# A change to a kernel

A Trainium2 kernel in Tile. Each change is traced through the code before it is run; then its result is given, and at the end why.

## The inputs

From the reference program:

~~~python
D_MODEL = 1024
BATCH = 1
SEQ = 1024
DEPTH = 1
DEC_BATCH = 1
DEC_SEQ = 32
PAST_LEN = 128
CHUNK = 64
D_MIX = D_MODEL
CONV_DIM = D_MIX // 2
CONV_WIDTH = 3
N_HEADS = 8
HEAD_DIM = (D_MIX - CONV_DIM) // N_HEADS
N_KV_HEADS = 2
GROUP = N_HEADS // N_KV_HEADS
N_IDX_HEADS = 8
IDX_DIM = 64
TOPK_MAX = 256
N_BUCKETS = 32
REL_MAX_DIST = 128
D_FF = 4 * D_MODEL
Q_BLOCK = 128
ALPHA = (2 * DEPTH) ** 0.25
BETA = (8 * DEPTH) ** -0.25
LN_EPS = 1e-5
NEG = -1e30
SPLIT_SIZES = (CONV_DIM, CONV_DIM, CONV_DIM, N_HEADS * HEAD_DIM, N_KV_HEADS * HEAD_DIM,
               N_KV_HEADS * HEAD_DIM, N_IDX_HEADS * IDX_DIM, IDX_DIM, N_IDX_HEADS)
D_IN_PROJ = sum(SPLIT_SIZES)
kernel_name = "hybrid_conv_dsa_streaming_step"
_drawn_inputs = setup_inputs
def setup_inputs(seed: int = 0) -> dict:
    key = jax.random.key(seed)
    ks = jax.random.split(key, 20)
    f32 = jnp.float32
    nrm = lambda k, shape, s: jax.random.normal(k, shape, f32) * s
    return {
        "x_prompt": nrm(ks[0], (BATCH, SEQ, D_MODEL), 1.0),
        "x_sample": nrm(ks[1], (DEC_BATCH, DEC_SEQ, D_MODEL), 1.0),
        "cache_k": nrm(ks[2], (DEPTH, DEC_BATCH, PAST_LEN, N_KV_HEADS, HEAD_DIM), 1.0),
        "cache_v": nrm(ks[3], (DEPTH, DEC_BATCH, PAST_LEN, N_KV_HEADS, HEAD_DIM), 1.0),
        "cache_kidx": nrm(ks[4], (DEPTH, DEC_BATCH, PAST_LEN, IDX_DIM), 1.0),
        "state_conv": nrm(ks[5], (DEPTH, DEC_BATCH, CONV_WIDTH - 1, CONV_DIM), 1.0),
        "w_in": nrm(ks[6], (DEPTH, D_MODEL, D_IN_PROJ), D_MODEL ** -0.5),
        "conv_w": nrm(ks[7], (DEPTH, CONV_WIDTH, CONV_DIM), CONV_WIDTH ** -0.5),
        "w_o": nrm(ks[8], (DEPTH, D_MIX, D_MODEL), BETA * D_MIX ** -0.5),
        "ln1_g": 1.0 + nrm(ks[9], (DEPTH, D_MODEL), 0.02),
        "ln1_b": nrm(ks[10], (DEPTH, D_MODEL), 0.02),
        "w_ff1": nrm(ks[11], (DEPTH, D_MODEL, D_FF), D_MODEL ** -0.5),
        "w_ff2": nrm(ks[12], (DEPTH, D_FF, D_MODEL), BETA * D_FF ** -0.5),
        "ln2_g": 1.0 + nrm(ks[13], (DEPTH, D_MODEL), 0.02),
        "ln2_b": nrm(ks[14], (DEPTH, D_MODEL), 0.02),
        "rel_bias": nrm(ks[15], (N_BUCKETS, N_HEADS), 0.1),
    }
def setup_inputs(seed=0):
    import zlib
    import numpy as np
    out = dict(_drawn_inputs(seed))
    spreads = {}
    factors = {'ln1_g': 2.73, 'ln1_b': 2.764, 'ln2_g': 2.748, 'ln2_b': 2.873, 'rel_bias': 8.0}
    for name, (base, spread) in spreads.items():
        noise = np.random.default_rng([zlib.crc32(name.encode()), seed]).standard_normal(out[name].shape)
        drawn = base * np.exp(spread * noise) if base else spread * noise
        out[name] = __import__('jax').numpy.asarray(drawn.astype(out[name].dtype))
    for name, factor in factors.items():
        out[name] = (out[name] * factor).astype(out[name].dtype)
    return out
~~~

## The kernel

This version passes the check below. Parts that the changes do not touch are left out, as marked.

~~~python
import math
from contextlib import ExitStack
import numpy as np
import concourse.bass as bass
import concourse.tile as tile
from concourse import mybir
from concourse._compat import with_exitstack
F32 = mybir.dt.float32
F32R = mybir.dt.float32r
BF16 = mybir.dt.bfloat16
I32 = mybir.dt.int32
AF = mybir.ActivationFunctionType
OP = mybir.AluOpType
PSUM = bass.MemoryType.PSUM
DRAM = bass.MemoryType.DRAM
T, TP, TS, D = 1056, 1024, 32, 1024
KALL = 1184
CHUNKS = [(0, 384), (384, 384), (768, 288)]
H, Q = 528, 264
QUARTERS = [(792, Q), (528, Q), (264, Q), (0, Q)]
CLASSIC = (14, 30, 15, 31)
PAIRS = [(0, 1, 2, 3, 4), (5, 6, 7, 8, 9), (10, 11, 12, 13)]
IDX_CHUNKS = [(256, 384), (640, 416)]
Q_LO = 256
ALPHA = 2.0 ** 0.25
EPS = 1e-5
TB = 3
SB = 6
LB = 6
PB = 3
MMB, QKB, TRB, PVB = 1, 2, 3, 1
WB, RB = 3, 2
WB2, RB2, XR = 6, 3, 4
NEGP = -(2.0 ** 100)
LOWEST = -(2.0 ** 126)
BIG = 2.0 ** 127
KP = 160
PLAN = (
# ... lines 39 to 48 left out
MID = tuple("w00 w01 w02 x20 w03 w04 l10 l11 l12 x10 w05 w06 w07 l00 f00 f10 f01 l01 f11 l02 x00 tt "
            "f20 f30 f21 f31 f02 f12 f22 f32 f03 f13 f23 f33".split())
def native(t, g2, i0):
    return t == 7
E = mybir.EngineType
ORDERED = {E.DVE, E.Activation, E.Pool, E.PE, E.SP}
def f32(ap):
    return ap.bitcast(F32)
@with_exitstack
def hybrid_layer(ctx, tc, xT, win, wkw, wo, w1, w2, ckT, cv, ckiT, scT, cw, lnp, rb, cst, oh,
                 yT, kT_o, vT_o, kiT_o, pc_o, sc_o):
    nc = tc.nc
    V, S, G, PE = nc.vector, nc.scalar, nc.gpsimd, nc.tensor
    consts = ctx.enter_context(tc.tile_pool(name="consts", bufs=1))
    dram = ctx.enter_context(tc.tile_pool(name="dram", bufs=1, space=DRAM))
    big = ctx.enter_context(tc.tile_pool(name="big", bufs=1))
    area = big.tile([128, 8 * T], F32R, name="area")
    small = ctx.enter_context(tc.tile_pool(name="small", bufs=3))
    early = ExitStack()
    wp = early.enter_context(tc.tile_pool(name="wp", side="right", bufs=WB))
    scr = early.enter_context(tc.tile_pool(name="scr", side="right", bufs=1))
    def new_whl():
        return wp.tile([128, 2, 512], F32R, name="whl")
    def new_wraw():
        return wp.tile([128, 512], F32, name="wraw", bufs=RB)
    phase1 = ExitStack()
    ph = phase1.enter_context(tc.tile_pool(name="ph", bufs=1))
    proj_phase = ExitStack()
    pa = proj_phase.enter_context(tc.tile_pool(name="pa", bufs=1))
    psum = proj_phase.enter_context(tc.tile_pool(name="psum", bufs=1, space=PSUM))
    def mm_ps():
        return psum.tile([128, 512], F32, name="mm", bufs=3)
    def qk_ps():
        return psum.tile([128, 512], F32, name="qk", bufs=4)
    def tr_ps():
        return psum.tile([128, 512], F32, name="tr", bufs=1)
    def split(raw, hi, lo, lo_eng=None, hi_eng=None):
        if hi_eng is None:
            S.activation(hi, raw, AF.Copy)
        else:
            hi_eng.tensor_copy(hi, raw)
        (lo_eng or G).tensor_tensor(lo, raw, f32(hi), op=OP.subtract)
    def load_w(src, K, M):
        his, los = [], []
        for k0 in range(0, K, 4):
            hl = new_whl()
            hi, lo = hl[:, 0, :4 * M], hl[:, 1, :4 * M]
            raw = new_wraw()[:, :4 * M]
            nc.sync.dma_start(raw, src[:, k0 * M:(k0 + 4) * M])
            split(raw, hi, lo)
            for k in range(4):
                his.append(hi[:, k * M:(k + 1) * M])
                los.append(lo[:, k * M:(k + 1) * M])
        return his, los
    def dense(ps, wh, wl, xh, xl, cols):
        K = len(xh)
        for k in range(K):
            a, b = xh[k][:, cols], xl[k][:, cols]
            PE.matmul(ps, wh[k], a, start=(k == 0), stop=False)
            PE.matmul(ps, wh[k], b, start=False, stop=False)
            PE.matmul(ps, wl[k], a, start=False, stop=(k == K - 1))
    def part(o, i, n):
        return area[:, o + i * n:o + i * n + n]
    def tmp(shape, name, dt=F32, bufs=TB):
        n = int(np.prod(shape[1:]))
        t = pa.tile([128, 1200], dt, name=name, tag="t", bufs=bufs)
        v = t[:shape[0], :n]
        if len(shape) == 3:
            v = v.rearrange("p (a b) -> p a b", a=shape[1])
        return v
    def stg(shape, name, dt=F32):
        n = int(np.prod(shape[1:]))
        t = pa.tile([128, 384], dt, name=name, tag="g", bufs=SB)
        v = t[:shape[0], :n]
        if len(shape) == 3:
            v = v.rearrange("p (a b) -> p a b", a=shape[1])
        return v
    def slot(shape, name, dt=F32R):
        n = int(np.prod(shape[1:]))
        t = pa.tile([128, T], dt, name=name, tag="s", bufs=8)
        v = t[:shape[0], :n]
        if len(shape) == 3:
            v = v.rearrange("p (a b) -> p a b", a=shape[1])
        return v
    kih = tmp([128, KALL], "kih", F32R)
    kil = tmp([128, KALL], "kil", F32R)
    xt = [big.tile([128, 2, T], F32R, name=f"xh{i}", tag=f"big{i}") for i in range(4)]
# ... lines 136 to 139 left out
    def load_x(k, m, c0, n):
        raw = slot([128, m, n], "xraw", F32)
        nc.sync.dma_start(raw, xsrc[:, k:k + m, c0:c0 + n])
        split(raw, xt[k // 2][:, k % 2:k % 2 + m, c0:c0 + n], xl2[:, k:k + m, c0:c0 + n], lo_eng=V)
# ... lines 144 to 148 left out
    cs = consts.tile([128, 384], F32, name="cs")
    nc.sync.dma_start(cs, cst)
    ident, anti, ones = cs[:, 0:128], cs[:, 128:256], cs[:, 256:384]
    lnw = consts.tile([128, 4, 8], F32, name="lnw")
    nc.scalar.dma_start(lnw, lnp)
    cwt = consts.tile([128, 4, 3], F32, name="cwt")
    nc.scalar.dma_start(cwt, cw)
    eps = consts.tile([128, 1], F32, name="eps")
    V.memset(eps, EPS)
    antir = consts.tile([128, 128], F32R, name="antir")
# ... lines 159 to 162 left out
    def proj(src, M, chunks, evac, w=None):
        wh, wl = w or load_w(src, 8, M)
        for c0, n in chunks:
            ps = mm_ps()
            dense(ps[:M, :n], wh, wl, xh, xl, slice(c0, c0 + n))
            evac(ps, c0, n)
    def key_col(c0, n):
        if c0 + n > TP:
            m = TP - c0
            return [(0, m, KP + c0), (m, n - m, 128)]
        return [(0, n, KP + c0)]
    ckr = small.tile([64, 128], F32, name="ckr", bufs=1)
    nc.scalar.dma_start(ckr, ckiT)
    wi = consts.tile([128, 9, 8], F32, name="wi")
    def evac_kw(ps, c0, n):
        raw = stg([72, n], "kw_raw")
        V.tensor_copy(raw, ps[:72, :n])
        nc.sync.dma_start(kiT_o[:, c0:c0 + n], raw[:64])
        for t in range(max(2, c0 // 128), (c0 + n + 127) // 128):
            R = 128 if t < 8 else 32
# ... lines 183 to 196 left out
    def stack_evac(ps, n, even, odd):
        S.activation(even[0:64], ps[0:64, :n], AF.Copy, scale=0.125)
        S.activation(odd[64:128], ps[64:128, :n], AF.Copy, scale=0.125)
        V.scalar_tensor_tensor(even[64:128], ps[0:64, :n], 0.125, f32(even[0:64]), op0=OP.mult, op1=OP.subtract)
        V.scalar_tensor_tensor(odd[0:64], ps[64:128, :n], 0.125, f32(odd[64:128]), op0=OP.mult, op1=OP.subtract)
    qi = [slot([128, T - Q_LO], f"qi{h}") for h in range(8)]
    def index_queries(chunk):
        for j in range(4):
            def evac_qi(ps, c0, n, j=j):
                o = slice(c0 - Q_LO, c0 - Q_LO + n)
                stack_evac(ps, n, qi[2 * j][:, o], qi[2 * j + 1][:, o])
            proj(win[j], 128, [chunk], evac_qi)
    def key_chunks(N):
        c = (N + 511) // 512
        return [(i * (N // c), N // c) for i in range(c)]
    score = {}
    def scores(t):
        R, N, k0 = (128, (t + 1) * 128, KP) if t < 8 else (32, 160, 0)
        s = ph.tile([128, N], F32, name=f"s{t}")
# ... lines 216 to 235 left out
    rbt = small.tile([32, 8], F32, name="rbt", bufs=1)
# ... lines 237 to 241 left out
    far = small.tile([8, 1], F32, name="far", bufs=1)
# ... lines 243 to 245 left out
    vd = dram.tile([8, 384], F32, name="vd")
    nc.sync.dma_start(vd, vb)
    kh = [ph.tile([128, KALL], F32R, name=f"kh{g}") for g in range(2)]
    kl = [ph.tile([128, KALL], F32R, name=f"kl{g}") for g in range(2)]
    def key_split(src, kc, m):
        for g in range(2):
            a, b = slice(64 * g, 64 * g + 64), slice(64 - 64 * g, 128 - 64 * g)
            for p in (a, b):
                S.activation(kh[g][p, kc:kc + m], src[a], AF.Copy)
            V.tensor_tensor(kl[g][a, kc:kc + m], src[a], f32(kh[g][a, kc:kc + m]), op=OP.subtract)
            V.tensor_copy(kl[g][b, kc:kc + m], f32(kl[g][a, kc:kc + m]))
# ... lines 257 to 259 left out
    def evac_k(ps, c0, n):
        raw = stg([128, n], "k_raw")
        S.activation(raw, ps[:, :n], AF.Copy)
        nc.sync.dma_start(kT_o[:, c0:c0 + n], raw)
        for o, m, kc in key_col(c0, n):
            key_split(ps[:, o:o + m], kc, m)
    proj(win[4], 128, CHUNKS, evac_k)
    vv = ph.tile([128, 10, 256], F32R, name="vv")
    def v_split(src, i, R):
        v3 = src.rearrange("p (g d) -> p g d", g=2)
        hi = vv[:R, i].rearrange("p (g d) -> p g d", g=4)[:, 0:4:3, :]
        S.activation(hi, v3, AF.Copy)
        V.tensor_tensor(vv[:R, i, 64:192].rearrange("p (g d) -> p g d", g=2), v3, f32(hi), op=OP.subtract)
    def evac_v(ps, c0, n):
        raw = stg([128, n], "v_raw")
        S.activation(raw, ps[:, :n], AF.Copy)
        nc.sync.dma_start(vT_o[:, c0:c0 + n], raw)
        for o in range(0, n, 128):
            R = min(128, n - o)
            vt = tr_ps()
            PE.transpose(vt[:R, :128], raw[:, o:o + R], ident)
            i = (c0 + o) // 128
            v_split(vt[:R, :128], i if i < 8 else 9, R)
# ... lines 283 to 289 left out
        def evac_gc(ps, c0, n, gc=gc):
            gc[c0] = stg([128, n], "gc")
            S.activation(gc[c0], ps[:, :n], AF.Copy)
# ... lines 293 to 296 left out
        def evac_h(ps, c0, n, gc=gc, u=u):
            m = min(n, TP - c0)
            V.tensor_tensor(u[:, 2 + c0:2 + c0 + m], ps[:, :m], gc[c0][:, :m], op=OP.mult)
            if m < n:
                V.tensor_tensor(u[:, TP + 4:T + 4], ps[:, m:n], gc[c0][:, m:n], op=OP.mult)
# ... lines 302 to 307 left out
        def evac_gb(ps, c0, n, u=u, i=i, ch=ch, cl=cl):
            y = stg([128, n], "y")
            m = min(n, TP - c0)
            for o, w, uc in ([(0, m, c0)] if m == n else [(0, m, c0), (m, n - m, TP + 2)]):
                yo = y[:, o:o + w]
                S.activation(yo, u[:, uc:uc + w], AF.Copy, scale=cwt[:, i, 0:1])
                for tap in (1, 2):
                    to = stg([128, n], "tap")[:, o:o + w]
                    S.activation(to, u[:, uc + tap:uc + tap + w], AF.Copy, scale=cwt[:, i, tap:tap + 1])
                    G.tensor_tensor(yo, yo, to, op=OP.add)
            V.tensor_tensor(y, ps[:, :n], y, op=OP.mult)
            split(y, ch[:, c0:c0 + n], cl[:, c0:c0 + n])
        proj(win[8 + 3 * i], 128, CHUNKS, evac_gb)
    qd = dram.tile([8, 128, T], F32R, name="qd")
    for j in range(4):
        def evac_q(ps, c0, n, j=j):
            qe, qo = stg([128, n], "qe", F32R), stg([128, n], "qo", F32R)
            stack_evac(ps, n, qe, qo)
            nc.sync.dma_start(f32(qd[2 * j, :, c0:c0 + n]), f32(qe))
            nc.sync.dma_start(f32(qd[2 * j + 1, :, c0:c0 + n]), f32(qo))
# ... lines 328 to 332 left out
    z = [big.tile([128, 2, T], F32, name=f"z{i}", tag=f"big{i}") for i in range(4)]
    def w_o_conv(d, w, ch, cl, cols, chunk, xr):
        c0, n = chunk
        ps = mm_ps()
        dense(ps[:, :n], *w, ch, cl, cols)
        nc.scalar.dma_start(xr, xT[d * 128:d * 128 + 128, c0:c0 + n])
        V.scalar_tensor_tensor(z[d // 2][:, d % 2, c0:c0 + n], xr, ALPHA, ps[:, :n], op0=OP.mult, op1=OP.add)
# ... lines 340 to 343 left out
    def topk(ts, on_act):
        nb = len(ts)
        cand = small.tile([128, nb], I32, name="cand")
        cnt = small.tile([128, nb], F32, name="cnt")
        v = small.tile([128, nb], I32, name="v")
        dims = [(score[t], score[t].shape[0], score[t].shape[1], 256 if t < 8 else 40) for t in ts]
        V.memset(cnt, 0.0)
        def junk(R, N):
            return scr.tile([128, 768], F32, name="junka" if on_act else "junk").bitcast(BF16)[:R, :N]
        def scratch(R, n, name):
            return scr.tile([128, 768], F32, name=name)[:R, :n]
# ... lines 355 to 374 left out
        if on_act:
            up = small.tile([128, 2, nb], F32, name="up", bufs=1)
# ... lines 377 to 386 left out
            x = small.tile([128, nb], I32, name="x", bufs=1)
# ... lines 388 to 390 left out
        for i, (s, R, N, k) in enumerate(dims):
            th = f32(cand[:R, i:i + 1])
            V.tensor_scalar(junk(R, N), s, th, -float(k), op0=OP.is_gt, op1=OP.add, accum_out=cnt[:R, i:i + 1])
            lim = small.tile([128, 1], F32, name="lim", bufs=1)
            V.tensor_scalar(lim[:R], cnt[:R, i:i + 1], -NEGP, None, op0=OP.mult)
            prev = 0.0
            for c, n in key_chunks(N):
# ... lines 398 to 401 left out
                if c + n < N:
                    carry = small.tile([128, 1], F32, name="carry", bufs=1)
# ... lines 404 to 411 left out
    pb = phase1.enter_context(tc.tile_pool(name="pb", reuse_waits="tile", bufs=1))
    psums = ExitStack()
    psum_m = psums.enter_context(tc.tile_pool(name="psum_m", reuse_waits="tile", bufs=MMB, space=PSUM))
    psum_b = phase1.enter_context(tc.tile_pool(name="psum_b", reuse_waits="tile", bufs=1, space=PSUM))
    def mm_ps():
        return psum_m.tile([128, 512], F32, name="mm_b")
    def st_ps():
        return psum_m.tile([128, 512], F32, name="st_b", bufs=1)
    def qk_ps():
        return psum_b.tile([128, 512], F32, name="qk_b", bufs=QKB)
    def tr_ps():
        return psum_b.tile([128, 512], F32, name="tr_b", bufs=TRB)
    qs_, ao_, done = {}, {}, {}
    def load_q(t, g):
        R = 128 if t < 8 else 32
        qs_[t, g] = pb.tile([128, 4, R], F32R, name="q", bufs=3)
        G.dma_start(qs_[t, g], qd[4 * g:4 * g + 4, :, t * 128:t * 128 + R].rearrange("h p t -> p h t"))
    def pv_ps():
        return psum_b.tile([128, 512], F32, name="pv_b", bufs=PVB)
    hh, hl = [], []
    for g in range(2):
        hh.append(pb.tile([128, 4, 256], F32R, name=f"hh{g}"))
        hl.append(pb.tile([128, 4, 256], F32R, name=f"hl{g}"))
        hr = pb.tile([128, 4, 256], F32, name="hr", tag="pt", bufs=PB)
# ... lines 436 to 440 left out
    edge = consts.tile([128, 256], F32, name="edge")
# ... lines 442 to 444 left out
    def at_part(chunk, lo):
        c0, n = chunk
        o = at_o[c0] + 4 * n * lo
        return area[:, o:o + 4 * n].rearrange("p (k t) -> p k t", k=4)
    def att_softmax(t, g2):
# ... lines 450 to 457 left out
        mx = small.tile([128, 2, 2], F32, name="mx")
        ls = []
        for i in range(2):
            L = pb.tile([128, 1024], F32, name="L", tag="L", bufs=LB)[:R, :N]
# ... lines 462 to 476 left out
        nm = small.tile([128, 2], F32, name="nm")
# ... lines 478 to 482 left out
        sm = small.tile([128, 2], F32, name="sm")
        for h in range(2):
            S.activation(ls[h], ls[h], AF.Exp, bias=nm[:R, h:h + 1], accum_out=sm[:R, h:h + 1])
        rs = small.tile([128, 2], F32, name="rs")
# ... lines 487 to 490 left out
    def att_values(t, g2, ls):
        R = 128 if t < 8 else 32
        kts = list(range(t + 1)) if t < 8 else [8, 9]
        g, q0 = g2 // 2, t * 128
        if g2 == 0:
            ao_[t] = pb.tile([128, 4, 128], F32, name="ao")
        ao = ao_[t]
        pv = pv_ps()
        for i0 in range(0, len(kts), 2):
            pair = kts[i0:i0 + 2]
            ps = tr_ps()
            for i, kt in enumerate(pair):
                K = 128 if kt < 9 else 32
# ... lines 504 to 506 left out
            pt = pb.tile([128, 2, 512], F32R, name="pt", tag="pt", bufs=PB)
# ... lines 508 to 514 left out
            for i, kt in enumerate(pair):
                K = 128 if kt < 9 else 32
# ... lines 517 to 532 left out
    def w_o_attn(d, c0, n, w=None):
        wh, wl = w or load_w(wo[d][:, 512:1024], 4, 128)
        ps = mm_ps()
        hi, lo = at_part((c0, n), 0), at_part((c0, n), 1)
        dense(ps[:, :n], wh, wl, [hi[:, k] for k in range(4)], [lo[:, k] for k in range(4)], slice(0, n))
        zs = z[d // 2][:, d % 2, c0:c0 + n]
        V.tensor_tensor(zs, ps[:, :n], zs, op=OP.add)
    def wide(name, n):
        return scr.tile([128, 768], F32, name=name).rearrange("p (a b) -> p a b", a=2)[:, :, :n]
    def ln_mean(c0, n, add_eng):
        cols = slice(c0, c0 + n)
        s1 = wide("junk", n)
        for i in range(1, 4):
            add_eng.tensor_tensor(s1, z[0][:, :, cols] if i == 1 else s1, z[i][:, :, cols], op=OP.add)
        mean = st_ps()
        for a in range(2):
            PE.matmul(mean[:, :n], ones, s1[:, a], start=(a == 0), stop=(a == 1))
        return mean
# ... lines 551 to 566 left out
    def ln_scale(c0, n, which, var):
        rstd = scr.tile([128, 384], F32, name="rstd")
        S.activation(rstd[:, :n], var[:, :n], AF.Sqrt, bias=eps)
        V.reciprocal(rstd[:, :n], rstd[:, :n])
        for j in range(8):
            zj = z[j // 2][:, j % 2, c0:c0 + n]
            V.scalar_tensor_tensor(zj, zj, lnw[:, 2 * which, j:j + 1], rstd[:, :n], op0=OP.mult, op1=OP.mult)
    def ln(c0, n, which, add_eng):
        mean = ln_mean(c0, n, add_eng)
        ln_scale(c0, n, which, ln_var(c0, n, add_eng, mean))
    def conv_job(d):
        w = load_w(wo[d][:, 0:512], 4, 128)
        w_o_conv(d, w, conv0_h, conv0_l, slice(0, 384), CHUNKS[0],
                 scr.tile([128, 768], F32, name="tie")[:, :384])
# ... lines 581 to 614 left out
    wp2 = ctx.enter_context(tc.tile_pool(name="wp2", reuse_waits="tile", bufs=1))
    ff = ctx.enter_context(tc.tile_pool(name="ff", reuse_waits="tile", bufs=1))
    psum2 = psums.enter_context(tc.tile_pool(name="psum2", reuse_waits="tile", bufs=6, space=PSUM))
    class Ring:
        def __init__(self, *parts, n):
            self.parts = [t[:, o + i * n:o + i * n + n] for t, o, m in parts for i in range(m)]
            self.at = -1
        def next(self):
            self.at += 1
            return self.parts[self.at % len(self.parts)]
    whl_ring = Ring((wp2.tile([128, WB2 * 1024], F32R, name="whl2"), 0, WB2), n=1024)
    wraw_ring = Ring((wp2.tile([128, RB2 * 512], F32, name="wraw2"), 0, RB2), n=512)
    xraw_t = wp2.tile([128, XR * H], F32, name="xraw2")
    xraw, r_ring = Ring((xraw_t, 0, XR), n=H), Ring((xraw_t, 0, 2 * XR), n=Q)
    B = 8 * H
    def part_tile(tag, dt, name):
        return (right[0] if tag == "t3" else ff).tile([128, B], dt, name=name, tag=tag)
    def new_whl():
        return whl_ring.next().rearrange("p (a b) -> p a b", a=2)
    def new_wraw():
        return wraw_ring.next()
    def mm_ps():
        return psum2.tile([128, 512], F32, name="mm2")
    def form_part(t, o=0):
        return t[:, o:o + B].rearrange("p (a k t) -> p a k t", a=2, k=4)
    bt = {n: part_tile(n, F32R, f"b{n}") for n in ("11", "21", "22", "12")}
    xf = {n: form_part(t) for n, t in bt.items()}
    zd = dram.tile([8, 128, T], F32, name="zd")
    hd = dram.tile([14, 7, 128, H], F32, name="hd")
    he = dram.tile([4, 128, T], F32, name="he")
    def x1_part(k, c0, n):
        b = xf[f"{1 + k // 4}{1 + c0 // H}"]
        o = c0 % H
        return b[:, 0, k % 4, o:o + n], b[:, 1, k % 4, o:o + n]
# ... lines 649 to 661 left out
    def ff1(e, w, chunk):
        c0, n = chunk
        ps = mm_ps()
        parts = [x1_part(k, c0, n) for k in range(8)]
        dense(ps[:, :n], *w, [a for a, _ in parts], [b for _, b in parts], slice(0, n))
        r = r_ring.next()
        S.activation(r, ps[:, :n], AF.Relu)
        V.tensor_tensor(r, ps[:, :n], r, op=OP.mult)
        nc.sync.dma_start(he[e, :, c0:c0 + n], r)
    right = []
    def combine_x1():
        early.close()
        rp = ctx.enter_context(tc.tile_pool(name="rp", side="right", reuse_waits="tile", bufs=1))
        right.append(rp)
        right.append(rp.tile([128, 4096], F32, name="at"))
        xf["t1"] = form_part(area, 0)
        xf["t2"] = form_part(area, B)
        xf["t3"] = form_part(part_tile("t3", F32R, "bt3"))
        xf["t4"] = form_part(part_tile("12", F32R, "bt4"))
        def split_sum(name, i, raw, eng):
            hi = xf[name][:, 0, 2 * i:2 * i + 2]
            S.activation(hi, raw, AF.Copy)
            eng.tensor_tensor(xf[name][:, 1, 2 * i:2 * i + 2], raw, f32(hi), op=OP.subtract)
# ... lines 685 to 699 left out
    acc_pool = ctx.enter_context(tc.tile_pool(name="acc", reuse_waits="tile", bufs=4, space=PSUM))
    def new_acc():
        return acc_pool.tile([128, 2, 512], F32, name="acc")[:, :, :Q]
    def halves(ap):
        return ap.rearrange("p (c t) -> p c t", c=2)
    def split_w(raw):
        hl = new_whl()
        split(raw, hl[:, 0], hl[:, 1])
        return hl
    def add_w(a, b, op):
        s = new_wraw()[:, :512]
        V.tensor_tensor(s, a, b, op=op)
        return s
    def three(ps, wh, wl, xhi, xlo, start, stop, more=False):
        PE.matmul(ps, wh, xhi, start=start, stop=False, skip_group_check=more)
        PE.matmul(ps, wh, xlo, start=False, stop=False, skip_group_check=more)
        PE.matmul(ps, wl, xhi, start=False, stop=stop, skip_group_check=more)
    class Step:
        def __init__(self, load=(), prep=(), mm=(), post=()):
            self.load, self.prep, self.mm, self.post = [list(a) for a in (load, prep, mm, post)]
    rings = [big.tile([128, 4, H], F32, name=f"ring{i}", tag=f"big{i}") for i in range(4)]
    at = right[1]
    aw = {n: Ring((at, 1024 * i, 2), n=512) for i, n in enumerate(("11", "21", "22", "12"))}
    def ff1_steps(p):
        unit = [rings[(2 * p + i // 4) % 4][:, i % 4] for i in range(7)]
        X, Y, Z, W, T1, T2, T4 = unit
        A, S_, acc = {}, {}, {}
        def load(name):
            def f():
                j, o = (16 * (name[0] == "2") + p, 512 * (name[1] == "2"))
                A[name] = aw[name].next()
                nc.sync.dma_start(A[name], w1[j][:, o:o + 512])
            return f
        def step(loads, form, to, xn, post):
            hl = []
            first = to.islower()
            def mm():
                if first:
                    acc[to] = new_acc()
                ps, b, w = acc[to.lower()], xf[xn], hl[0]
                for c in range(2):
                    for k in range(4):
                        cols = slice(c * Q, c * Q + Q)
                        three(ps[:, c], w[:, 0, k * 128:k * 128 + 128], w[:, 1, k * 128:k * 128 + 128],
                              b[:, 0, k, cols], b[:, 1, k, cols], first and k == 0, k == 3, not first)
            return Step([load(n) for n in loads], [lambda: hl.append(split_w(form()))], [mm], [lambda: post(acc[to.lower()])])
        def s1():
            S_[1] = add_w(A["21"], A["22"], OP.add)
            return S_[1]
        def s2():
            S_[2] = add_w(s1(), A["11"], OP.subtract)
            return S_[2]
        def e1(a):
            S.activation(halves(X), a, AF.Copy)
        def e6(b):
            V.tensor_tensor(halves(X), b, halves(X), op=OP.add)
        def e5(c):
            V.tensor_tensor(halves(Y), c, halves(X), op=OP.add)
        def e7(d):
            V.tensor_tensor(halves(Y), d, halves(Y), op=OP.add)
            V.scalar_tensor_tensor(Y, Y, 0.0, Y, op0=OP.max, op1=OP.mult)
            nc.sync.dma_start(hd[p, 2], Y)
        def e2(a):
            S.activation(halves(W), a, AF.Relu)
            V.tensor_tensor(halves(W), a, halves(W), op=OP.mult)
            nc.sync.dma_start(hd[p, 0], W)
        def e3(c):
            V.tensor_tensor(halves(Z), c, halves(X), op=OP.add)
            V.scalar_tensor_tensor(Z, Z, 0.0, Z, op0=OP.max, op1=OP.mult)
            V.tensor_tensor(T1, Z, W, op=OP.subtract)
            nc.sync.dma_start(hd[p, 3], T1)
            V.tensor_tensor(Z, Y, Z, op=OP.subtract)
            nc.sync.dma_start(hd[p, 5], Z)
            V.tensor_tensor(T2, Y, T1, op=OP.subtract)
            nc.sync.dma_start(hd[p, 4], T2)
        def e4(d):
            V.tensor_tensor(halves(X), d, halves(X), op=OP.add)
            V.scalar_tensor_tensor(X, X, 0.0, X, op0=OP.max, op1=OP.mult)
            nc.sync.dma_start(hd[p, 1], X)
            V.tensor_tensor(T4, X, T2, op=OP.subtract)
            nc.sync.dma_start(hd[p, 6], T4)
        steps = [
            step(["11"], lambda: A["11"], "a", "11", e1),
            step(["21", "22"], s2, "b", "t2", e6),
            step([], lambda: S_[1], "c", "t1", e5),
            step([], lambda: add_w(A["11"], A["21"], OP.subtract), "d", "t3", e7),
            step(["12"], lambda: A["12"], "A", "21", e2),
            step([], lambda: add_w(A["12"], S_[2], OP.subtract), "C", "22", e3),
            step([], lambda: A["22"], "D", "t4", e4),
        ]
        if p in (0, 13):
            steps.insert(1, steps.pop(4))
        return steps
    FORM = {"11": 0, "21": 1, "22": 2, "t1": 3, "t2": 4, "t3": 5, "t4": 6}
    z = []
    xhl = Ring((bt["21"], 0, 4), n=2 * H)
    n2_ring = Ring((at, 0, 5), n=512)
    rings2 = {}
    def ring2(name):
        if not rings2:
            w = part_tile("11", F32, "w_a")
            rings2["11"] = Ring((w, 0, 5), n=512)
            rings2["21"] = Ring((w, 2560, 3), n=512)
        if name == "12" and "12" not in rings2:
            w = part_tile("22", F32, "w_b")
            rings2["12"] = Ring((w, 0, 5), n=512)
            rings2["u"] = Ring((w, 2560, 3), n=H)
        if name == "22" or name == "21" and "22" not in rings2:
            if "22" not in rings2:
                w = part_tile("t3", F32, "w_c")
                rings2["21"].parts += Ring((w, 0, 2), n=512).parts
                rings2["22"] = Ring((w, 1024, 5), n=512)
                rings2["u"].parts += Ring((w, 3584, 1), n=H).parts
        if name in ("n1", "ln") and "n1" not in rings2:
            w = part_tile("12", F32, "w_d")
            rings2["n1"] = Ring((w, 0, 5), n=512)
            rings2["ln"] = Ring((w, 2560, 3), (at, 2560, 2), n=H)
        return rings2[name]
    def load_z(i):
        def f():
            z.append(big.tile([128, 2, T], F32, name=f"zz{i}", tag=f"big{i}"))
            nc.sync.dma_start(z[i], zd[2 * i:2 * i + 2].rearrange("j p t -> p j t"))
        return f
    def z_half(d, half):
        return z[d // 2][:, d % 2, half * H:half * H + H]
    def hidden_raw():
        return xraw.next()
    def keep(accs, ci, first):
        for d in range(4):
            if ci == 0 and first:
                S.activation(halves(rings2["u"].parts[d]), accs[d], AF.Copy)
            else:
                V.tensor_tensor(halves(rings2["u"].parts[d]), accs[d], halves(rings2["u"].parts[d]), op=OP.add)
    def add_z(m, half, scaled=False):
        def f(accs):
            for d in range(4):
                zs = halves(z_half(4 * m + d, half))
                if scaled:
                    V.scalar_tensor_tensor(zs, zs, ALPHA, accs[d], op0=OP.mult, op1=OP.add)
                else:
                    V.tensor_tensor(zs, accs[d], zs, op=OP.add)
        return f
    def fold(d):
        def f():
            for i, (m, half) in enumerate(((1, 0), (1, 1), (0, 1))):
                zs = z_half(4 * m + d, half)
                (V if i == 0 else G).tensor_tensor(zs, zs, rings2["u"].parts[d], op=OP.add)
        return f
    def ff2_chunk(ci, pairs):
        A, n1, n2, accs = {}, {}, {}, {}
        def load_a(name, p):
            def f():
                t = ring2(name).next()
                nc.sync.dma_start(t, w2[16 * (name[1] == "2") + p, :, 512 * (name[0] == "2"):][:, :512])
                A[name, p] = t
            return f
        def form_s2(p):
            n1[p], n2[p] = ring2("n1").next(), n2_ring.next()
            V.tensor_tensor(n1[p], A["21", p], A["22", p], op=OP.add)
            V.tensor_tensor(n2[p], n1[p], A["11", p], op=OP.subtract)
            return n2[p]
        def product(loads, form, to, xn, post):
            first = to.islower()
            to = to.lower()
            out = []
            for i, p in enumerate(pairs):
                got = {}
                def load_x(p=p, got=got):
                    got["x"] = hidden_raw()
                    nc.sync.dma_start(got["x"], hd[p, FORM[xn]])
                def prep(p=p, got=got):
                    got["w"] = split_w(form(p))
                    hl = xhl.next().rearrange("p (a b) -> p a b", a=2)
                    split(got["x"], hl[:, 0], hl[:, 1], lo_eng=V)
                    got["x"] = hl
                def mm(i=i, got=got):
                    if first and i == 0:
                        accs[to] = [new_acc() for _ in range(4)]
                    hl, x = got["w"], got["x"]
                    for d in range(4):
                        wh, wl = (hl[:, a, d * 128:d * 128 + 128] for a in range(2))
                        for c in range(2):
                            cols = slice(c * Q, c * Q + Q)
                            three(accs[to][d][:, c], wh, wl, x[:, 0, cols], x[:, 1, cols],
                                  first and i == 0, i == len(pairs) - 1, not first)
                out.append(Step([load_a(n, p) for n in loads] + [load_x], [prep], [mm]))
            out[-1].post.append(lambda: post(accs[to]))
            return out
        def by_features(form, xn, place, post, groups):
            got = {p: {} for p in pairs}
            def load(p):
                def f():
                    got[p]["raw"] = hidden_raw()
                    nc.sync.dma_start(got[p]["raw"], hd[p, FORM[xn]])
                return f
            def prep(*ps):
                def f():
                    raw = [form(p) for p in ps]
                    for p, r in zip(ps, raw):
                        w, x = place(pairs.index(p))
                        split(r, *w)
                        split(got[p]["raw"], *x, lo_eng=V)
                        got[p]["w"], got[p]["x"] = w, x
                return f
            def step(d, cs):
                acc = []
                def mm():
                    acc.append(new_acc())
                    for c in cs:
                        cols = slice(c * Q, c * Q + Q)
                        for i, p in enumerate(pairs):
                            wh, wl = (a[:, d * 128:d * 128 + 128] for a in got[p]["w"])
                            xhi, xlo = (a[:, cols] for a in got[p]["x"])
                            three(acc[0][:, c], wh, wl, xhi, xlo, i == 0, i == len(pairs) - 1)
                return Step(mm=[mm], post=[lambda: post(d, acc[0], cs)])
            return [load(p) for p in pairs], [prep(*ps) for ps in groups], step
        def new_pair():
            hl = new_whl()
            return hl[:, 0], hl[:, 1]
        def new_x():
            hl = xhl.next().rearrange("p (a b) -> p a b", a=2)
            return hl[:, 0], hl[:, 1]
        late = []
        def place5(i):
            return new_pair(), new_x()
        def place3(i):
            if i == 2:
                late.append(part_tile("22", F32R, "w3"))
            o = 1024 * (i - 2)
            w = new_pair() if i < 2 else (late[0][:, o:o + 512], late[0][:, o + 512:o + 1024])
            return w, tuple(area[:, (4 * i + j) * H:(4 * i + j) * H + H] for j in range(2))
        def post5(d, acc, cs):
            for m in (1, 0):
                zs = halves(z_half(4 * m + d, 1))
                V.tensor_tensor(zs, acc, zs, op=OP.add)
        def post3(d, acc, cs):
            for c in cs:
                zs = z_half(d, 1)[:, c * Q:c * Q + Q]
                V.tensor_tensor(zs, acc[:, c], zs, op=OP.add)
        P1 = product(["11"], lambda p: A["11", p], "a", "11", lambda a: keep(a, ci, True))
        P2 = product(["12"], lambda p: A["12", p], "A", "21", add_z(0, 0, ci == 0))
        P6 = product(["21", "22"], form_s2, "b", "t2", lambda a: keep(a, ci, False))
        P7 = product([], lambda p: add_w(A["11", p], A["21", p], OP.subtract), "c", "t3", add_z(1, 1, ci == 0))
        P4 = product([], lambda p: A["22", p], "C", "t4", add_z(1, 0, ci == 0))
        if ci == len(PAIRS) - 1:
            P5 = by_features(lambda p: n1[p], "t1", place5, post5, [(p,) for p in pairs])
            P3 = by_features(lambda p: add_w(A["12", p], n2[p], OP.subtract), "22", place3, post3, [pairs[:1], pairs[1:2], pairs[2:]])
            return P1, P2, P6, P7, P4, P5, P3
        P5 = product([], lambda p: n1[p], "d", "t1", add_z(1, 1))
        P3 = product([], lambda p: add_w(A["12", p], n2[p], OP.subtract), "D", "22", add_z(0, 1, ci == 0))
        return P1, P2, P6, P7, P4, P5, P3
    def run(steps, ahead, ahead_load):
        n, prepared = len(steps), 0
        for i in range(-ahead_load, n):
            if i + ahead_load < n:
                for f in steps[i + ahead_load].load:
                    f()
            while prepared < min(n, i + ahead + 1 if i > 0 else min(2, i + ahead + 1)):
                for f in steps[prepared].prep:
                    f()
                prepared += 1
            if i >= 0:
                for f in steps[i].mm + steps[i].post:
                    f()
    eh, ew = {}, {}
    def classic_x(e, half):
        got = []
        def load():
            got.append(ring2("ln").parts[e])
            nc.sync.dma_start(got[0], he[e, :, half * H:half * H + H])
        def prep():
            hi, lo = (area[:, i * H:i * H + H] for i in (4 * e + 2 * half, 4 * e + 2 * half + 1))
            split(got[0], hi, lo, lo_eng=V)
            eh[e, half] = hi, lo
        return load, prep
    ew_parts = []
    def classic_w(e, m):
        got = []
        def load():
            got.append(ring2("ln").parts[e][:, :512])
            nc.sync.dma_start(got[0], w2[CLASSIC[e], :, m * 512:m * 512 + 512])
        def prep():
            if not ew_parts:
                ew_parts.extend(Ring((part_tile(("11", "t3")[m], F32R, f"ew{m}"), 0, 8), n=512).parts)
            ts = [ew_parts.pop(0) for _ in range(2)]
            split(got[0], *ts)
            ew[e, m] = ts
        return load, prep
    def classic(d, half, c, ps):
        cols = slice(c * Q, c * Q + Q)
        o = d % 4 * 128
        for e in range(4):
            wh, wl = ew[e, d // 4]
            xhi, xlo = eh[e, half]
            three(ps, wh[:, o:o + 128], wl[:, o:o + 128], xhi[:, cols], xlo[:, cols], e == 0, e == 3)
    def unit(tag):
        return ring2("ln").parts[("s1", "s2", "sqa", "sqb", "rstd").index(tag)].rearrange("p (a b) -> p a b", a=2)
    def small_sum(pairs):
        ps = new_acc()[:, 0]
        for i, (a, b) in enumerate(pairs):
            PE.matmul(ps, a, b, start=(i == 0), stop=(i == len(pairs) - 1))
        return ps
    def scaled_out(c0, n, rstd, js):
        for j in js:
            zj = z[j // 2][:, j % 2, c0:c0 + n]
            V.scalar_tensor_tensor(zj, zj, lnw[:, 2, j:j + 1], rstd, op0=OP.mult, op1=OP.mult)
            S.activation(zj, zj, AF.Identity, bias=lnw[:, 3, j:j + 1])
            nc.sync.dma_start(yT[j * 128:j * 128 + 128, c0:c0 + n], zj)
    def ln2_parts(c0, n):
        cols = slice(c0, c0 + n)
        got = {}
        def total():
            got["s1"] = unit("s1")
            for i in range(1, 4):
                G.tensor_tensor(got["s1"], z[0][:, :, cols] if i == 1 else got["s1"], z[i][:, :, cols], op=OP.add)
        def centre():
            mean = small_sum([(ones, got["s1"][:, a]) for a in range(2)])
            got["s2"] = unit("s2")
            for i in range(4):
                zi = z[i][:, :, cols]
                V.tensor_tensor(zi, zi, mean[:, None].to_broadcast([128, 2, n]), op=OP.subtract)
                if i == 0:
                    S.activation(got["s2"], zi, AF.Square)
                else:
                    sq = unit("sqa" if i % 2 else "sqb")
                    S.activation(sq, zi, AF.Square)
                    G.tensor_tensor(got["s2"], got["s2"], sq, op=OP.add)
        def root():
            var = small_sum([(ones, got["s2"][:, a]) for a in range(2)])
            got["rstd"] = unit("rstd")[:, 0]
            S.activation(got["rstd"], var, AF.Sqrt, bias=eps)
            V.reciprocal(got["rstd"], got["rstd"])
        return (total, centre, root, lambda: scaled_out(c0, n, got["rstd"], range(4)),
                lambda: scaled_out(c0, n, got["rstd"], range(4, 8)))
    def plain_step(q, d):
        got = []
        def mm():
            got.append(new_acc()[:, 0])
            classic(d, q // 2, q % 2, got[0])
        def post():
            zs = z_half(d, q // 2)[:, q % 2 * Q:q % 2 * Q + Q]
            V.tensor_tensor(zs, got[0], zs, op=OP.add)
        return Step(mm=[mm], post=[post])
    def plain(q):
        return [plain_step(q, d) for d in range(8)]
    def last_quarter():
        c0, n = H + Q, Q
        cols = slice(c0, c0 + n)
        got = {}
        steps = plain(3)
        def ztile(d):
            return z[d // 2][:, d % 2, cols]
        def centre(d, e):
            e.tensor_tensor(ztile(d), ztile(d), got["off"], op=OP.add)
        def square(d):
            sq = got["sq"] = unit("sqa" if d % 2 else "sqb")[:, 0]
            sums = got["sums"]
            S.activation(sums[:, 1] if d == 0 else sq, ztile(d), AF.Square)
            if 0 < d < 7:
                V.tensor_tensor(sums[:, 0], ztile(0) if d == 1 else sums[:, 0], ztile(d), op=OP.add)
                V.tensor_tensor(sums[:, 1], sums[:, 1], sq, op=OP.add)
        def offset():
            mid = small_sum([(ones, z[0][:, a, cols]) for a in range(2)])
            got["off"] = n2_ring.parts[0][:, :Q]
            S.activation(got["off"], mid, AF.Copy, scale=-4.0)
            for i in range(4, 8):
                centre(i, G)
        def begin():
            got["sums"] = unit("s1")
            for i in range(4):
                centre(i, V)
                square(i)
        def end():
            sums = got["sums"]
            mean = small_sum([(ones, sums[:, 0]), (ones, ztile(7))])
            var = small_sum([(ones, sums[:, 1]), (ones, got["sq"])])
            mean2 = unit("s2")[:, 0]
            S.activation(mean2, mean, AF.Square)
            pair = unit("rstd")
            mean1, rstd = pair[:, 0], pair[:, 1]
            S.activation(mean1, mean, AF.Copy)
            for i in range(4):
                zi = z[i][:, :, cols]
                e, m = (V, mean) if i < 2 else (G, mean1)
                e.tensor_tensor(zi, zi, m[:, None].to_broadcast([128, 2, n]), op=OP.subtract)
                if i == 0:
                    V.tensor_tensor(mean2, var, mean2, op=OP.subtract)
                    S.activation(rstd, mean2, AF.Sqrt, bias=eps)
                if i == 1:
                    V.reciprocal(rstd, rstd)
                if i > 0:
                    scaled_out(c0, n, rstd, range(2 * i - 2, 2 * i if i < 3 else 8))
        steps[2].post.append(offset)
        steps[3].post.append(begin)
        for d in range(4, 8):
            steps[d].post.append(lambda d=d: square(d))
        steps[7].post.append(end)
        return steps
    steps = [st for p in range(14) for st in ff1_steps(p)]
    n = len(steps)
    for ci, pairs in enumerate(PAIRS):
        P1, P2, P6, P7, P4, P5, P3 = ff2_chunk(ci, pairs)
        steps += P1 + P2 + P6 + P7 + P4
        if ci < len(PAIRS) - 1:
            steps += P5 + P3
    for i in range(4):
        steps[n + (2, 3, 8, 9)[i]].load.append(load_z(i))
    for j in range(8):
        load, prep = classic_x(j % 4, j // 4)
        steps[n + 36 + 4 * j].load.append(load)
        steps[n + 36 + 4 * j].prep.append(prep)
    for j in range(4):
        P7[j].post.insert(0, fold(j))
    qs = [plain(0), plain(1), plain(2), last_quarter()]
    (load5, prep5, step5), (load3, prep3, step3) = P5, P3
    M5 = [step5(d, (0, 1)) for d in range(4)]
    M3 = [[step3(d, (c,)) for d in range(4)] for c in range(2)]
    steps += qs[0] + qs[1] + M5 + M3[0] + qs[2] + M3[1] + qs[3]
    for j in range(4):
        for m, st in enumerate((qs[0][j // 2], qs[0][4 + j // 2])):
            load, prep = classic_w(j, m)
            st.load.append(load)
            st.prep.append(prep)
        qs[0][5 + j // 2].load.append(load5[j])
        qs[1][3 + j].prep.append(prep5[j])
        M5[1 + j // 2].load.append(load3[j])
    M5[3].prep += prep3
    for q, when in ((0, (qs[1][0], qs[1][3], qs[1][6], M5[0], M5[1])),
                  (1, (M5[0], M5[2], M3[0][1], qs[2][0], qs[2][2])),
                  (2, (M3[1][0], M3[1][3], qs[3][2], qs[3][4], qs[3][5]))):
        for f, st in zip(ln2_parts(q * Q, Q), when):
            st.post.append(f)
    with tc.manual_schedule(engines=ORDERED):
        run(steps, 3, 6)
def _consts():
    cst = np.zeros((128, 384), np.float32)
    cst[:, 0:128] = np.eye(128)
    cst[:, 128:256] = np.eye(128)[::-1]
    cst[:, 256:384] = 1.0 / D
    rel = np.arange(384) - 255
    n = np.abs(rel)
    large = 8 + sum((n >= e).astype(np.int64) for e in (12, 16, 23, 32, 46, 64, 91))
    bucket = np.where(rel > 0, 16, 0) + np.where(n < 8, n, large)
    oh = (np.arange(32)[:, None] == bucket[None, :]).astype(np.float32)
    return cst, oh
def _tiles(w, cols):
    k = w.shape[0] // 128
    return w[:, cols].reshape(k, 128, -1).transpose(1, 0, 2).reshape(128, -1)
# ... lines 1148 to 1177 left out
_OUTS = [(D, T), (128, T), (128, T), (64, T), (128, 4, 2), (128, 4, 2)]
def kernel(**inputs):
    import concourse.bacc as _bacc
    from concourse.bass_utils import run_bass_kernel_spmd as _run
    nc = _bacc.Bacc("TRN2", target_bir_lowering=False, num_devices=1)
    arrays, args = {}, []
    for name, a in _layout({k: np.asarray(v) for k, v in inputs.items()}).items():
        a = np.ascontiguousarray(a)
        arrays[f"in_{name}_dram"] = a
        args.append(nc.dram_tensor(f"in_{name}_dram", a.shape, mybir.dt.from_np(a.dtype), kind="ExternalInput").ap())
    for i, shape in enumerate(_OUTS):
        args.append(nc.dram_tensor(f"out_{i}_dram", shape, F32, kind="ExternalOutput").ap())
    with tile.TileContext(nc, schedule_with_timeline_sim=True) as tc:
        hybrid_layer(tc, *args)
    r = _run(nc, [arrays], core_ids=[0])
    yT, kT, vT, kiT, pc, sc = (np.asarray(r.results[0][f"out_{i}_dram"]) for i in range(len(_OUTS)))
    def rows(a):
        return np.ascontiguousarray(a.T)
    def conv(a):
        return np.ascontiguousarray(a.transpose(2, 1, 0).reshape(1, 1, 2, 512))
# ... lines 1198 to 1202 left out
~~~

## The check

Each version is built for the chip and then run in the instruction-level simulator with its race detector on. The run must end, and the outputs must be finite and agree with the reference within bounds. A version can fail by a data race, a semaphore race, a deadlock, NaN or inf, wrong values, a read of memory that it has not written, or a refusal by the build. The simulator fills memory that was never written with NaN and refuses most reads of bytes that still belong to an earlier tile. Tile gives a tile its slot at its first write; tiles of one tag take their slots in the order in which the code first writes them, while other ready work may be reordered; a deadlock over slots is found when the kernel is built.

## Change 1, to the kernel above

~~~diff
--- before.py
+++ after.py
@@ -839,11 +839,10 @@
                 else:
                     V.tensor_tensor(zs, accs[d], zs, op=OP.add)
         return f
-    def fold(d):
+    def fold(d, m, half, eng):
         def f():
-            for i, (m, half) in enumerate(((1, 0), (1, 1), (0, 1))):
-                zs = z_half(4 * m + d, half)
-                (V if i == 0 else G).tensor_tensor(zs, zs, rings2["u"].parts[d], op=OP.add)
+            zs = z_half(4 * m + d, half)
+            eng.tensor_tensor(zs, zs, rings2["u"].parts[d], op=OP.add)
         return f
     def ff2_chunk(ci, pairs):
         A, n1, n2, accs = {}, {}, {}, {}
@@ -868,10 +867,10 @@
                     got["x"] = hidden_raw()
                     nc.sync.dma_start(got["x"], hd[p, FORM[xn]])
                 def prep(p=p, got=got):
-                    got["w"] = split_w(form(p))
+                    raw = form(p)
                     hl = xhl.next().rearrange("p (a b) -> p a b", a=2)
                     split(got["x"], hl[:, 0], hl[:, 1], lo_eng=V)
-                    got["x"] = hl
+                    got["x"], got["w"] = hl, split_w(raw)
                 def mm(i=i, got=got):
                     if first and i == 0:
                         accs[to] = [new_acc() for _ in range(4)]
@@ -897,8 +896,8 @@
                     raw = [form(p) for p in ps]
                     for p, r in zip(ps, raw):
                         w, x = place(pairs.index(p))
+                        split(got[p]["raw"], *x, lo_eng=V)
                         split(r, *w)
-                        split(got[p]["raw"], *x, lo_eng=V)
                         got[p]["w"], got[p]["x"] = w, x
                 return f
             def step(d, cs):
@@ -929,19 +928,20 @@
             w = new_pair() if i < 2 else (late[0][:, o:o + 512], late[0][:, o + 512:o + 1024])
             return w, tuple(area[:, (4 * i + j) * H:(4 * i + j) * H + H] for j in range(2))
         def post5(d, acc, cs):
-            for m in (1, 0):
-                zs = halves(z_half(4 * m + d, 1))
-                V.tensor_tensor(zs, acc, zs, op=OP.add)
+            u = rings2["u"].parts[d]
+            V.tensor_tensor(halves(u), acc, halves(u), op=OP.add)
+            fold(d, 1, 1, G)()
         def post3(d, acc, cs):
             for c in cs:
                 zs = z_half(d, 1)[:, c * Q:c * Q + Q]
                 V.tensor_tensor(zs, acc[:, c], zs, op=OP.add)
+        ends = ci == len(PAIRS) - 1
         P1 = product(["11"], lambda p: A["11", p], "a", "11", lambda a: keep(a, ci, True))
         P2 = product(["12"], lambda p: A["12", p], "A", "21", add_z(0, 0, ci == 0))
-        P6 = product(["21", "22"], form_s2, "b", "t2", lambda a: keep(a, ci, False))
-        P7 = product([], lambda p: add_w(A["11", p], A["21", p], OP.subtract), "c", "t3", add_z(1, 1, ci == 0))
-        P4 = product([], lambda p: A["22", p], "C", "t4", add_z(1, 0, ci == 0))
-        if ci == len(PAIRS) - 1:
+        P6 = product(["21", "22"] if ends else [], form_s2, "b", "t2", lambda a: keep(a, ci, False))
+        P7 = product([] if ends else ["21"], lambda p: add_w(A["11", p], A["21", p], OP.subtract), "c", "t3", add_z(1, 1, ci == 0))
+        P4 = product([] if ends else ["22"], lambda p: A["22", p], "C", "t4", add_z(1, 0, ci == 0))
+        if ends:
             P5 = by_features(lambda p: n1[p], "t1", place5, post5, [(p,) for p in pairs])
             P3 = by_features(lambda p: add_w(A["12", p], n2[p], OP.subtract), "22", place3, post3, [pairs[:1], pairs[1:2], pairs[2:]])
             return P1, P2, P6, P7, P4, P5, P3
@@ -1099,17 +1099,18 @@
     n = len(steps)
     for ci, pairs in enumerate(PAIRS):
         P1, P2, P6, P7, P4, P5, P3 = ff2_chunk(ci, pairs)
-        steps += P1 + P2 + P6 + P7 + P4
         if ci < len(PAIRS) - 1:
-            steps += P5 + P3
+            steps += P1 + P2 + P7 + P4 + P6 + P5 + P3
+        else:
+            steps += P1 + P2 + P6 + P7 + P4
     for i in range(4):
-        steps[n + (2, 3, 8, 9)[i]].load.append(load_z(i))
+        steps[n + (-1, 0, 8, 9)[i]].load.append(load_z(i))
     for j in range(8):
         load, prep = classic_x(j % 4, j // 4)
         steps[n + 36 + 4 * j].load.append(load)
         steps[n + 36 + 4 * j].prep.append(prep)
     for j in range(4):
-        P7[j].post.insert(0, fold(j))
+        P4[j].post.insert(0, fold(j, 1, 0, V))
     qs = [plain(0), plain(1), plain(2), last_quarter()]
     (load5, prep5, step5), (load3, prep3, step3) = P5, P3
     M5 = [step5(d, (0, 1)) for d in range(4)]
@@ -1123,6 +1124,7 @@
         qs[0][5 + j // 2].load.append(load5[j])
         qs[1][3 + j].prep.append(prep5[j])
         M5[1 + j // 2].load.append(load3[j])
+        M3[0][j].post.append(fold(j, 0, 1, V))
     M5[3].prep += prep3
     for q, when in ((0, (qs[1][0], qs[1][3], qs[1][6], M5[0], M5[1])),
                   (1, (M5[0], M5[2], M3[0][1], qs[2][0], qs[2][2])),
~~~

### Trace

**Step 1, the diff in order.**
- `fold` becomes one addition with `m, half, eng`. It touches `rings2["u"].parts[d]` and z.
- `product.prep` splits the hidden tile before the weights. It touches the xhl and whl rings.
- `by_features.prep` swaps its two `split` calls in the same way.
- `post5` adds its accumulator into `u`, then folds `u` into z (1,1) on G.
- `P6/P7/P4`: for the first two chunks, the "21" and "22" loads move from P6 to P7 and P4.
- Step order for the first two chunks becomes P1 P2 P7 P4 P6 P5 P3.
- `load_z` offsets change from (2, 3, 8, 9) to (-1, 0, 8, 9). Tags big0 and big1 are affected.
- Fold (1,0) hangs on P4, and fold (0,1) hangs on `M3[0][j].post`.

**Step 2, step numbers.** `ff1_steps` gives 7 steps for each of 14 values of p, so n = 98. Chunks 0 and 1 have 35 steps each, so chunk 2 starts at 168. There P1 is 168-171, P2 172-175, P6 176-179, P7 180-183 and P4 184-187. Then qs[0] is 188-195, qs[1] 196-203, M5 204-207 and M3[0] 208-211. In `run(steps, 3, 6)`, iteration i emits the loads of step i+6, then the preps up to step i+3, then the matmuls and posts of step i.

**Step 3, prep reordering.** Does the swapped split order lose data? `raw = form(p)` is evaluated before the x split, and `split_w(raw)` follows. Each call advances its own ring once, as before. xhl has 4 parts and steps i to i+3 hold exactly 4; whl has `WB2` = 6. In `by_features`, `place` runs before both splits either way. No value changes.

**Step 4, moved loads.** Is every A present before its form?
- In chunk 0, P7[0] is step 108. Its "21" load is emitted at iteration 102 and its prep at 105.
- P4[0] is step 113, with its "22" load at 107 and prep at 110.
- P6[0] is step 118. Its prep at 115 reads "11", "21" and "22", all loaded by then.
- The ring "21" call at iteration 102 also creates `w_c` and appends the fourth u part. `keep` first needs that part in the post of step 102, after that iteration's loads.

Ring reuse also holds. Chunk 1 loads "11" from iteration 127 and "21" from 137, while chunk 0's last `form_s2` is prepared at 119. n1 and n2 are written in preps 115-119 and read by P5 and P3 before chunk 1 rewrites them. The closing lines are the five-part Rings.

**Step 5, accumulators.** Does P7/P4 before P6 break a group? "c"/"C" share one set of four, "b" uses the next, and "d"/"D" the one after. `keep` of "b" still adds onto a `u` that P1 wrote. In chunk 0, P7 scales (1,1) before P5 adds to it, so ALPHA is applied first. Sums stay right.

**Step 6, load_z.** Does zz0 take big0 too early? It is emitted at iteration 91, zz1 at 92. Unit tiles for p=12 are rings (24 % 4) = 0 and 1, and their last post is iteration 90; p=13 uses rings 2 and 3. Those two keep their old offsets, emitted at iterations 100 and 101, after step 97. The releases wait only on earlier work.

**Step 7, algebra of the folds.** (1,0) gets P1+P6 in P4's post, before P5 enters u. `post5` makes u = P1+P6+P5, which goes to (1,1), and M3[0] adds it to (0,1). The old code added u and P5 to both, so the sums match.

**Step 8, lifetime of u.** Who owns the bytes of u when M5 and M3[0] touch them? `rings2["u"] = Ring((w, 2560, 3), n=H)` lies in `w_b`, tag "22". `rings2["u"].parts += Ring((w, 3584, 1), n=H).parts` lies in `w_c`, tag "t3". Previously the last use of u was the fold in P7's posts, steps 180-183. Now u is read and written at 204-207 (`post5`) and read at 208-211 (`fold(j, 0, 1, V)`).

Does anything take those tags in between? `classic_w` allocates `part_tile(("11", "t3")[m], F32R, f"ew{m}")`. For m = 0 four preps pop two of the 8 parts each and empty the list, so m = 1 allocates `ew1` on tag "t3". That prep is on qs[0][4], step 192, so it is emitted at iteration 189. The `rp` pool has `bufs=1`. The first write of `ew1`, `S.activation(hi, raw, AF.Copy)`, needs the slot of `w_c`, and `w_c` is released only after all its accessors. These now include `post5(3, ...)` at step 207 and `fold(3, 0, 1, V)` at step 211.

**Step 9, can those accessors go first?** The run is under `tc.manual_schedule(engines=ORDERED)`, with ACT, DVE, PE, Pool and SP in emitted order. Step 192 calls `classic(4, 0, 0, ps)`, which reads `ew[e, 1]`, the tile waiting for the slot. M5[3]'s matmuls are later on PE, and `post5` for d = 3 reads their accumulator. So ew1 waits for w_c, w_c waits for M5[3], and M5[3] waits on PE behind the read of ew1. The cycle is closed on every schedule.

**Step 10, the second tag.** `place3` at i == 2 allocates `w3` on tag "22" (`ff`, `bufs=1`). `M5[3].prep += prep3` emits it at iteration 204, before M5[0]'s post. It needs `w_b`, which holds u parts 0-2, still used by `post5` at 204-206 and by M3[0]. M3[0]'s matmuls read `w3` for pairs 2 and 3, and the folds follow those matmuls. This is another cycle of the same kind.

**Step 11, operands.** The new G addition has both inputs in SBUF, and the addition from `acc` runs on V with one PSUM input, so the Trainium skill's rule against GpSimd on PSUM is kept.

**Step 12, weighing.** The arithmetic, moved loads and z loads close. The longer life of u does not: the one-slot tags "t3" and "22" are handed to `ew1` and `w3` while `w_c` and `w_b` have accessors still to come. The cycle over t3 is met first and does not depend on timing. Stale or foreign bytes would require the slot to be given before release, which release after all accessors excludes. The forecast is a deadlock over slots found at the build.

Verdict before the run: it deadlocks (chance of passing: 4 in 100).

### Result

The version deadlocked.

~~~text
DeadlockException: Deadlock detected!
Tile ew1_13631 (needed by I-13632, InstActivation from kernel.py::87) is waiting for a slot of tag 't3' of pool 'rp' (bufs=1); all of that tag's slots are held by w_c_10876.
If the tiles on a line above must be live at the same time, raise bufs= for their tag or give some of them another tag.
  line 1192, in kernel: with tile.TileContext(nc, schedule_with_timeline_sim=True) as tc:
~~~

## Trying a fix

Steps 8 and 9 found it: `ew1_13631` waits in I-13632 for tag 't3', held by `w_c_10876` because of `post5` and the late `fold`. A repair must finish with `u` before `ew1` and `w3`; P5 can use the dead n1 bytes.

~~~diff
--- before.py
+++ after.py
@@ -814,4 +814,5 @@
             w = part_tile("12", F32, "w_d")
             rings2["n1"] = Ring((w, 0, 5), n=512)
+            rings2["p5"] = Ring((w, 0, 4), n=H)
             rings2["ln"] = Ring((w, 2560, 3), (at, 2560, 2), n=H)
         return rings2[name]
@@ -840,8 +841,8 @@
                     V.tensor_tensor(zs, accs[d], zs, op=OP.add)
         return f
-    def fold(d, m, half, eng):
+    def fold(d, m, half, eng, name="u"):
         def f():
             zs = z_half(4 * m + d, half)
-            eng.tensor_tensor(zs, zs, rings2["u"].parts[d], op=OP.add)
+            eng.tensor_tensor(zs, zs, rings2[name].parts[d], op=OP.add)
         return f
     def ff2_chunk(ci, pairs):
@@ -929,7 +930,6 @@
             return w, tuple(area[:, (4 * i + j) * H:(4 * i + j) * H + H] for j in range(2))
         def post5(d, acc, cs):
-            u = rings2["u"].parts[d]
-            V.tensor_tensor(halves(u), acc, halves(u), op=OP.add)
-            fold(d, 1, 1, G)()
+            S.activation(halves(rings2["p5"].parts[d]), acc, AF.Copy)
+            fold(d, 1, 1, G, "p5")()
         def post3(d, acc, cs):
             for c in cs:
@@ -1111,5 +1111,5 @@
         steps[n + 36 + 4 * j].prep.append(prep)
     for j in range(4):
-        P4[j].post.insert(0, fold(j, 1, 0, V))
+        P4[j].post[:0] = [fold(j, 1, 0, V), fold(j, 1, 1, G), fold(j, 0, 1, G)]
     qs = [plain(0), plain(1), plain(2), last_quarter()]
     (load5, prep5, step5), (load3, prep3, step3) = P5, P3
@@ -1125,5 +1125,5 @@
         qs[1][3 + j].prep.append(prep5[j])
         M5[1 + j // 2].load.append(load3[j])
-        M3[0][j].post.append(fold(j, 0, 1, V))
+        M3[0][j].post.append(fold(j, 0, 1, V, "p5"))
     M5[3].prep += prep3
     for q, when in ((0, (qs[1][0], qs[1][3], qs[1][6], M5[0], M5[1])),
~~~

All uses of `u` now end at step 187, before `ew1` is emitted at iteration 189 and `w3` at 204. P5 goes to 4 * 528 = 2112 columns of `w_d`, below the `ln` parts at 2560; the last n1 read is in the preps of iteration 199, and P5 is first stored at 204. No tile is added. P1+P6 and P5 still reach both second-half blocks. A fault elsewhere in the reordered chunks could still show. Chance of passing: 88 in 100.

The patched version passed the check.

The run confirms that the build orders the whole program and that the values agree; the patched version was not run on a chip. The patch cures the fault, and for `w3` on tag "22" as well as for `ew1`. It gives up the change's merged sum: two folds per d move back to before `ew1`, and `post5` gains an ACT copy. No run tested a hunk alone. The word "must" in the try goes too far: the message also names more slots for the tag or another tag, which were not tried.

## Why change 1 failed

The rule that decides the case comes from the code and the message: a one-slot tag passes on only after the old tile's last accessor, so under `manual_schedule(engines=ORDERED)` no such accessor may wait, through engine order or data, on an instruction that writes or reads the new tile.

In the passing kernel `fold` in P7's posts, steps 180 to 183, ended u's use before either tag was handed on.

On a chip. The build stops while the instructions are being ordered, so no program exists and nothing reaches a chip.

The trace in hindsight. Steps 8 and 9 decided it, and none of the deciding steps rests on left-out lines. The result settles the "t3" cycle. Step 10's second cycle, on tag "22", was not seen in a run, since the build stopped at the first. The patched version lacks it: the last uses of u parts 0 to 2 are the folds in the posts of steps 184 to 186, before `w3` is emitted at iteration 204. The sum of P5 then lies in `w_d`, whose tag "12" no later tile takes.

To carry over. When a change moves the last use of a ring part to a later step, find the tile that holds the part and its tag, and check which later tile takes that one-slot tag. If that tile's first write is emitted before the moved use, and the moved use waits, through the order of an engine or through data, on an instruction that writes or reads that tile, the build deadlocks.
